# A change to a kernel

A Trainium2 kernel in Tile for eight cores. Each change is traced through the code before it is run; then its result is given, and at the end why.

## The inputs

From the reference program:

~~~python
D_MODEL = 2048
BATCH = 1
SEQ = 128
DEPTH = 1
DEC_BATCH = 1
DEC_SEQ = 128
PAST_LEN = 128
GRID_W = 64
NA_HEADS = 8
HEAD_DIM = 128
NA_WIDTH = NA_HEADS * HEAD_DIM
FOURIER_GROUPS = 4
FOURIER_GROUP_DIM = 256
FOURIER_WIDTH = FOURIER_GROUPS * FOURIER_GROUP_DIM
WIN_ROWS_MAX = 8
WIN_COLS = 16
N_GROUPS = 4
EXPERTS_PER_GROUP = 4
N_EXPERTS = N_GROUPS * EXPERTS_PER_GROUP
TOP_K_FINE = 2
EXPERT_HIDDEN = 512
N_MOD = 6
IN_WIDTH = FOURIER_WIDTH + 3 * NA_WIDTH + 2 * D_MODEL
Q_BLOCK = 128
EPS = 1e-6
NEG_INF = -1e30
kernel_name = "hybrid_fnet_natten_hmoe_diffusion_step"
_drawn_inputs = setup_float32
def setup_float32(seed: int = 0) -> dict:
    key = jax.random.key(0)
    ks = jax.random.split(key, 24)
    f32 = jnp.float32
    def nrm(k, shape, scale):
        return jax.random.normal(k, shape, f32) * scale
    cache_shape = (DEC_BATCH, DEPTH, PAST_LEN, NA_HEADS, HEAD_DIM)
    return {
        "x_prompt": nrm(ks[0], (BATCH, SEQ, D_MODEL), 1.0),
        "x_sample": nrm(ks[1], (DEC_BATCH, DEC_SEQ, D_MODEL), 1.0),
        "cache_k_ctx": nrm(ks[2], cache_shape, 1.0),
        "cache_v_ctx": nrm(ks[3], cache_shape, 1.0),
        "c": nrm(ks[4], (DEC_BATCH, D_MODEL), 1.0),
        "c_ctx": nrm(ks[5], (D_MODEL,), 1.0),
        "norm1_g": 1.0 + nrm(ks[6], (DEPTH, D_MODEL), 0.02),
        "norm2_g": 1.0 + nrm(ks[7], (DEPTH, D_MODEL), 0.02),
        "w_ada": nrm(ks[8], (DEPTH, D_MODEL, N_MOD * D_MODEL), 0.5 * D_MODEL ** -0.5),
        "b_ada": nrm(ks[9], (DEPTH, N_MOD * D_MODEL), 0.01),
        "w_in": nrm(ks[10], (DEPTH, D_MODEL, IN_WIDTH), D_MODEL ** -0.5),
        "b_in": nrm(ks[11], (DEPTH, IN_WIDTH), 0.01),
        "w_fourier": nrm(ks[12], (DEPTH, FOURIER_WIDTH, D_MODEL), FOURIER_WIDTH ** -0.5),
        "w_na_o": nrm(ks[13], (DEPTH, NA_WIDTH, D_MODEL), NA_WIDTH ** -0.5),
        "rpb": nrm(ks[14], (DEPTH, NA_HEADS, 2 * WIN_ROWS_MAX - 1, 2 * WIN_COLS - 1), 0.02),
        "w_out": nrm(ks[15], (DEPTH, D_MODEL, D_MODEL), D_MODEL ** -0.5),
        "w_router_group": nrm(ks[16], (DEPTH, D_MODEL, N_GROUPS), D_MODEL ** -0.5),
        "b_router_group": nrm(ks[17], (DEPTH, N_GROUPS), 0.01),
        "w_router_expert": nrm(ks[18], (DEPTH, D_MODEL, N_EXPERTS), D_MODEL ** -0.5),
        "b_router_expert": nrm(ks[19], (DEPTH, N_EXPERTS), 0.01),
        "w_exp_gate": nrm(ks[20], (DEPTH, N_EXPERTS, D_MODEL, EXPERT_HIDDEN), D_MODEL ** -0.5),
        "w_exp_up": nrm(ks[21], (DEPTH, N_EXPERTS, D_MODEL, EXPERT_HIDDEN), D_MODEL ** -0.5),
        "w_exp_down": nrm(ks[22], (DEPTH, N_EXPERTS, EXPERT_HIDDEN, D_MODEL), EXPERT_HIDDEN ** -0.5),
        "final_norm_g": 1.0 + nrm(ks[23], (D_MODEL,), 0.02),
    }
def setup_float32(seed=0):
    import zlib
    import numpy as np
    out = dict(_drawn_inputs(seed))
    spreads = {}
    factors = {'cache_k_ctx': 2.994,
     'norm1_g': 2.919,
     'norm2_g': 6.919,
     'b_ada': 4.295,
     'b_in': 6.191,
     'rpb': 8.0,
     'b_router_group': 8.0,
     'b_router_expert': 8.0,
     'final_norm_g': 2.877}
    for name, (base, spread) in spreads.items():
        noise = np.random.default_rng([zlib.crc32(name.encode()), seed]).standard_normal(out[name].shape)
        drawn = base * np.exp(spread * noise) if base else spread * noise
        out[name] = __import__('jax').numpy.asarray(drawn.astype(out[name].dtype))
    for name, factor in factors.items():
        out[name] = (out[name] * factor).astype(out[name].dtype)
    return out
def setup_inputs():
    return {k: jnp.asarray(v).astype(jnp.bfloat16) for k, v in setup_float32(0).items()}
~~~

## The kernel

This version passes the check below. Parts that the changes do not touch are left out, as marked.

~~~python
import numpy as np
import ml_dtypes
import concourse.bass as bass
from concourse.libnrt import TRN2_NUM_CORES_PER_NODE, PhysicalAddress, logical_to_physical_core_id
from concourse.replica_groups import get_dma_mask_from_physical
from concourse import mybir
BF = mybir.dt.bfloat16
F32 = mybir.dt.float32
F16 = mybir.dt.float16
I32 = mybir.dt.int32
AF = mybir.ActivationFunctionType
OP = mybir.AluOpType
AX = mybir.AxisListType
RG = [list(range(8))]
ALL = ("core_a", "core_b", "hbm")
D = 2048
CAP = 64
STEP = 64
EPS = 1e-6
DEPTH = 4
def input_shard_spec():
    return {
# ... lines 23 to 46 left out
    iota = np.broadcast_to(np.where(slot < STEP, slot - 256, 512)[None, :], (128, CAP))
# ... lines 48 to 54 left out
    pick = np.zeros((128, 40))
# ... lines 56 to 60 left out
        lo = (r % 2) * 128
# ... lines 62 to 65 left out
        np.concatenate(dft, axis=1).astype(np.float16),
    )
def kernel(tc, ins, outs):
    nc = tc.nc
    V, S, G, T = nc.vector, nc.scalar, nc.gpsimd, nc.tensor
# ... lines 71 to 80 left out
    ):
        def acc(shape, dt=F32):
            return pacc.tile(shape, dt, name="acc", tag="acc")
        def trp(shape, dt=BF):
            return ptr.tile(shape, dt, name="tr", tag="tr")
        def st(shape, dt, name):
            return sb.tile(shape, dt, name=name)
        def big(name, tag, dt=BF, n=4096):
            return sb.tile([128, n], dt, name=name, tag=tag, bufs=1)
        def t2(name):
            return sb.tile([128, 2, 256], F32, name=name, tag="t2", bufs=7)
        junk_ps = pjk.tile([128, 512], F32, name="junk_ps")
        def warm_pe(n, mov):
            for _ in range(n):
                T.matmul(out=junk_ps[:], lhsT=ident, rhs=mov, start=True, stop=True)
        wd_hist = []
        def wload(out, in_, cut=2):
            n = out.shape[1]
            for lo, hi in ((0, n * (cut - 1) // cut), (n * (cut - 1) // cut, n)):
                d = nc.sync.dma_start(out=out[:, lo:hi], in_=in_[:, lo:hi])
                if len(wd_hist) >= DEPTH:
                    tc.add_manual_dep(
                        d.ins, wd_hist[-DEPTH].ins.name,
                        mybir.DependencyInfo(mybir.DependencyClass.Sync, mybir.DependencyReason.DATA),
                        reason="throttle",
                    )
                wd_hist.append(d)
        def w8():
            return wp.tile([128, 4096], BF, name="w8", tag="w8", bufs=12)
        def bcast(c, k, dst, src):
            return c.remote_dma_broadcast_einops(dst, src, remote_sem=c.sems[k], repeat="R p f -> S p R f")
        def link(arm, src, dst):
            src, dst = (logical_to_physical_core_id(arm.logical - arm.logical % 8 + r) for r in (src, dst))
            return get_dma_mask_from_physical(src, dst), PhysicalAddress.from_phys(dst)
        def engines(arm, src, dst):
            return bin(link(arm, src, dst)[0]).count("1")
        def p2p(c, arm, peer, sem, out, in_):
            mask, to = link(arm, arm.logical % 8, peer)
            c.remote_dma(out, in_, remote_sem=sem, pid=to.pnc, routing_id=to.rid, dma_engine_mask=mask)
            return bin(mask).count("1")
        def to_rank0(c, arm, sem, slot, mine):
            rank = arm.logical % 8
            if rank:
                p2p(c, arm, 0, sem, slot(rank), mine)
            return 0 if rank else sum(engines(arm, r, 0) for r in range(1, 8))
        mod1 = st([128, 8, 2, 2, 2], F32, "mod1")
        bufA = st([128, 8, 512], BF, "bufA")
        rAll = st([128, 8, 47], F32, "rAll")
        fAll = bufA[:, :, 0:256].bitcast(F16)
        naAll = sb.tile([128, 8, 256], F16, name="naAll", tag="na", bufs=1)
        mAll = big("mAll", "eM", F16).rearrange("p (r f) -> p r f", r=8)
        pairIn = st([128, 5, 256], F16, "pairIn")
        C1 = tc.collective(replica_groups=RG, shared_outs=[mod1[:], naAll[:], mAll, fAll, rAll[:], pairIn[:]], sems=10)
        cc = C1.__enter__()
        cst = st([128, 684 + CAP], BF, "cst")
        c_in = st([128, 2, 16], BF, "c_in")
# ... lines 137 to 141 left out
        wload(x_sb[:, 1, :], ins["x_sample"][0])
        ident, tri, ones, flip = (cst[:, i * 128:(i + 1) * 128] for i in range(4))
        iota = cst[:, 512:512 + CAP]
        ebm = cst[:, 512 + CAP:640 + CAP].rearrange("p (b m) -> p b m", b=2)
        i4c = cst[:, 640 + CAP:644 + CAP]
        pick = cst[0:64, 644 + CAP:684 + CAP]
        b_in, b_ada = ins["b_in"], ins["b_ada"]
# ... lines 149 to 155 left out
        pad = st([128, 2, 2, 8], F32, "pad")
        mx = st([128, 2, 2, 8], F32, "mx")
        mi = st([128, 2, 2, 8], mybir.dt.uint32, "mi")
        V.memset(pad[:], -3.0e38)
        G.dma_start(out=rows[0:96, 0, :], in_=b_ada[0].rearrange("(r c) -> r c", c=128))
        G.tensor_tensor(out=warm[:], in0=warm[:], in1=mhalf[:], op=OP.pow)
# ... lines 162 to 164 left out
        def load_ada(s):
            t = w8().rearrange("p (j n) -> p j n", j=16)
            src = ins["w_ada"][0, :, 2048 * s:2048 * (s + 1)][:, bass.ds(pid * 256, 256)].rearrange("(p j) n -> p j n", p=128)
            for h in range(2):
                wload(t[:, h * 8:(h + 1) * 8], src[:, h * 8:(h + 1) * 8])
            wada[s] = t
# ... lines 171 to 175 left out
        brr = st([128, 20], BF, "brr")
        gfb = st([128, 256], BF, "gfb")
        wr = st([128, 2, 20], BF, "wr")
# ... lines 179 to 181 left out
        G.dma_start(out=rows[64:80, 1, :], in_=ins["norm1_g"][0].rearrange("(h c) -> h c", h=16))
        G.dma_start(out=rows[0:64, 1, :], in_=b_in[0].rearrange("(r c) -> r c", c=128))
        G.dma_start(out=rows[80:96, 1, :], in_=ins["norm2_g"][0].rearrange("(h c) -> h c", h=16))
        G.dma_start(out=cdf[:, 0:256], in_=dftc[:, 0:256])
        G.dma_start(out=cdf[:, 256:768], in_=dftc[:, 256:][:, bass.ds(pid * 512, 512)])
        G.dma_start(out=bvrow[:], in_=b_in[0:1, 3072:4096][:, bass.ds(two * 256, 256)])
        G.dma_start(out=kc_n[:], in_=ins["cache_k_ctx"][0, 0, :, 0, :])
# ... lines 189 to 205 left out
            src = w_in[0, bass.ds(par * 1024, 1024), 1024 * i:1024 * (i + 1)][:, bass.ds(two * 256, 256)].rearrange("(j p) n -> p j n", p=128)
            wload(t, src)
            wi[nm] = t
        nc.sync.dma_start(out=wr[:, :, 0:4], in_=ins["w_router_group"][0].rearrange("(h p) n -> p h n", h=2))
        nc.sync.dma_start(out=wr[:, :, 4:20], in_=ins["w_router_expert"][0].rearrange("(h p) n -> p h n", h=2))
        for i, nm in ((0, "ga"), (1, "gb")):
            t = w8().rearrange("p (j n) -> p j n", j=16)
            for h in range(2):
# ... lines 214 to 219 left out
        wload(wF, ins["w_fourier"][0].rearrange("(j p) n -> p j n", p=128))
        wN = fn[:, 2048:4096].rearrange("p (j n) -> p j n", j=8)
        wload(wN, ins["w_na_o"][0].rearrange("(j p) n -> p j n", p=128))
        nc.sync.dma_start(out=brr[:, 0:4], in_=ins["b_router_group"][0:1, :].broadcast_to([128, 4]))
        nc.sync.dma_start(out=brr[:, 4:20], in_=ins["b_router_expert"][0:1, :].broadcast_to([128, 16]))
        nc.sync.dma_start(out=gfb[:], in_=ins["final_norm_g"][:].unsqueeze(0).broadcast_to([128, 256]))
        for s in (3, 4, 2, 5):
            load_ada(s)
        wO = w8().rearrange("p (j n) -> p j n", j=16)
        src = ins["w_out"][0].rearrange("(j p) n -> p j n", p=128)
        for h in range(2):
            wload(wO[:, h * 8:(h + 1) * 8], src[:, h * 8:(h + 1) * 8])
        wg, wu = {}, {}
        def load_gu(name, dst, e):
            halves = []
            for h in range(2):
                t = w8().rearrange("p (j n) -> p j n", j=8)
                src = ins[name][0, e, 1024 * h:1024 * (h + 1), :].rearrange("(j p) n -> p j n", p=128)
                for i in range(2):
                    wload(t[:, i * 4:(i + 1) * 4], src[:, i * 4:(i + 1) * 4])
                halves.append(t)
            dst[e] = halves
# ... lines 242 to 248 left out
                cols = bass.ds((two + q) % 4 * 512, 512) if e else slice(q * 512, (q + 1) * 512)
                wload(t[:, q % 2], ins["w_exp_down"][0, e, :, cols].rearrange("(k p) n -> p k n", p=128), cut=4 if (e, q) == (1, 3) else 2)
                wdn[e, q] = t[:, q % 2]
        sh2r = st([128, 16, 128], F16, "sh2r")
        ind = st([128, 128], BF, "ind")
        mh = st([128, 16, 64], F16, "mh")
        cs = st([128, 2, 16], F16, "cs")
        S.activation(cs[:], c_in[:], AF.Silu)
        hT = big("hT", "eC", F16)
# ... lines 258 to 261 left out
        ident16 = st([128, 128], F16, "ident16")
        ident32 = st([128, 128], F32, "ident32")
# ... lines 264 to 286 left out
        modT = st([128, 6, 2, 2], F32, "modT")
        mod01 = st([128, 2, 2, 2], F32, "mod01")
        def ada(s, out):
            ps = trp([128, 2, 2], F32)
            for h in range(2):
                for j in range(16):
                    T.matmul(out=ps[:, h, :], lhsT=wada[s][:, j, h * 128:(h + 1) * 128], rhs=cs[:, :, j], start=(j == 0), stop=(j == 15))
            V.tensor_tensor(out=out, in0=ps[:], in1=rT[:, 8 + 2 * s:10 + 2 * s].unsqueeze(2).broadcast_to([128, 2, 2]), op=OP.add)
        ada(1, mod01[:, 1])
        ada(0, mod01[:, 0])
        inc = bcast(cc, 0, mod1[:].rearrange("p r s h b -> p r (s h b)"), mod01[:].rearrange("p s h b -> p (s h b)"))
        cc.wait_inc(cc.sems[0], inc, acquire=[mod1[:]])
        G.memset(mh[:], 0.0)
        G.memset(sh2r[:], 0.0)
        G.memset(ind[:], 0.0)
        xc = st([128, 2, 256], BF, "xc")
        V.tensor_copy(xc[:], x_sb[:, :, bass.ds(pid * 256, 256)])
        S.activation(warm[:], mhalf[:], AF.Exp)
# ... lines 305 to 315 left out
        V.tensor_scalar(out=hb[:], in0=rT[:, 4:8], scalar1=0.5, scalar2=None, op0=OP.mult)
# ... lines 317 to 334 left out
        def proj(nm, col):
            ps = acc([128, 256])
            for j in range(16):
                T.matmul(out=ps[:], lhsT=wi[nm][:, j, col * 128:(col + 1) * 128], rhs=hT[:, j, :], start=(j == 0), stop=(j == 15))
            return ps
        def evac(ps, out, bias, func=AF.Identity, scale=1.0):
            S.activation(out, ps[:], func, bias=bias, scale=scale)
        parts = sb.tile([128, 2048], F16, name="parts", tag="teT", bufs=1)
# ... lines 343 to 352 left out
        ps = acc([128, 2, 256])
# ... lines 354 to 364 left out
        for i, (lo, hi) in enumerate(((0, 2), (2, 4), (4, 5))):
            cc.wait_inc(cc.sems[7 + i], incs[i], acquire=[pairIn[:, lo:hi]])
        th = sb.tile([128, 2, 2, 256], F32, name="th", tag="ye", bufs=1)
        def gate(gi, h):
            evac(proj(("ga", "gb")[gi], h), th[:, gi, h, :], hb[:, 2 * gi + h:2 * gi + h + 1], AF.Tanh, 0.5)
# ... lines 370 to 377 left out
        Xf = sb.tile([128, 2, 256], F16, name="Xf", tag="Pw", bufs=1)
# ... lines 379 to 393 left out
        ps = trp([128, 128])
# ... lines 395 to 399 left out
        T.matmul(out=fl_ps[:], lhsT=flip, rhs=rpbw[:], start=True, stop=True)
# ... lines 401 to 406 left out
        cc.wait_inc(cc.sems[1], inc, acquire=[fAll])
        SC = 128 ** -0.5
# ... lines 409 to 434 left out
        V.tensor_tensor(out=v16[:], in0=own, in1=got, op=OP.add)
# ... lines 436 to 455 left out
        cc.wait_inc(cc.sems[2], inc, acquire=[naAll[:]])
        ps = trp([128, 128], F16)
        T.transpose(ps[:], kT[:, 0:128], ident16[:])
        S.activation(kv[:, 0, :], ps[:], AF.Copy)
        V.tensor_tensor(out=kv[:, 1:2, :], in0=own[:, 0:1], in1=got[:, 0:1], op=OP.add)
# ... lines 461 to 468 left out
        V.scalar_tensor_tensor(out=m1[:], in0=th[:, 0], scalar=1.0, in1=psA[:], op0=OP.add, op1=OP.mult)
        xcT = st([128, 2, 256], BF, "xcT")
        ps = trp([128, 2, 2, 128])
# ... lines 472 to 477 left out
        mT = st([128, 2, 256], F16, "mT")
# ... lines 479 to 484 left out
        yAll = sb.tile([128, 2, 8, 130], F32, name="yAll", tag="eC", bufs=1)
        kvAll = sb.tile([128, 2, 8, 128], BF, name="kvAll", tag="na", bufs=1)
        G.memset(yAll[:], 0.0)
        G.memset(kvAll[:], 0.0)
        G.tensor_copy(kvAll[:, :, 0, :], kv[:])
        ada(3, modT[:, 3])
        rpay = st([128, 47], F32, "rpay")
        V.memset(rpay[:, 42:43], 0.0)
        ps = trp([64, 1], F32)
        for b in range(2):
# ... lines 495 to 499 left out
        ps = acc([128, 2, 256])
# ... lines 501 to 503 left out
        S.activation(shB[:], ps[:], AF.Copy)
        cc.wait_inc(cc.sems[3], inc_m, acquire=[mAll])
        ada(4, modT[:, 4])
        G2 = st([128, 2, 2], F32, "G2")
        V.scalar_tensor_tensor(out=G2[:], in0=modT[:, 4], scalar=1.0, in1=rT[:, 20:22].unsqueeze(2).broadcast_to([128, 2, 2]), op0=OP.add, op1=OP.mult)
        ada(2, modT[:, 2])
        ga1h = st([128, 2, 2], F32, "ga1h")
        V.tensor_scalar(out=ga1h[:], in0=modT[:, 2], scalar1=0.5, scalar2=None, op0=OP.mult)
        ada(5, modT[:, 5])
        V.tensor_copy(rpay[:, 43:47], modT[:, 5].rearrange("p h b -> p (h b)"))
        x2T, xGT = t2("x2T"), t2("xGT")
        sq = st([128, 2, 256], BF, "sq")
        for h in range(2):
            psO = acc([128, 256])
            for j in range(16):
                T.matmul(out=psO[:], lhsT=wO[:, j, h * 128:(h + 1) * 128], rhs=mAll[:, j // 2, (j % 2) * 256:(j % 2 + 1) * 256], start=(j == 0), stop=(j == 15))
            for b in range(2):
                sl = slice(b * 128, (b + 1) * 128)
                V.scalar_tensor_tensor(out=x2T[:, h, sl], in0=psO[:, sl], scalar=ga1h[:, h, b:b + 1], in1=xcT[:, h, sl], op0=OP.mult, op1=OP.add)
                V.tensor_scalar(out=xGT[:, h, sl], in0=x2T[:, h, sl], scalar1=G2[:, h, b:b + 1], scalar2=None, op0=OP.mult)
            S.activation(sq[:, h, :], x2T[:, h, :], AF.Square)
        r_ps = trp([128, 2, 32], F32)
# ... lines 526 to 536 left out
            for b in range(2):
                T.transpose(xG_ps[:, b, h * 128:(h + 1) * 128], xGT[:, h, b * 128:(b + 1) * 128], ident32[:])
        S.activation(xGs[:], xG_ps[:], AF.Copy)
        x2 = sb.tile([128, 2, 2, 256], BF, name="x2", tag="t2", bufs=7)
        x2_ps = acc([128, 2, 256])
        for h in range(2):
            for b in range(2):
                T.transpose(x2_ps[:, b, h * 128:(h + 1) * 128], x2T[:, h, b * 128:(b + 1) * 128], ident32[:])
        S.activation(x2[:, :, 0, :], x2_ps[:], AF.Copy)
        V.tensor_tensor(out=x2[:, :, 1, :], in0=x2_ps[:], in1=x2[:, :, 0, :], op=OP.subtract)
        pick32 = st([64, 40], F32, "pick32")
        V.tensor_copy(pick32[:], pick)
        warm_pe(3, x2[:, 0].rearrange("p k f -> p (k f)"))
        cc.wait_inc(cc.sems[5], inc_r, acquire=[rAll[:]])
        sf = rAll[:, :, 0:42].rearrange("p r (b f) -> p b f r", b=2)
        rstd2 = st([128, 2, 1], F32, "rstd2")
        V.tensor_reduce(out=rstd2[:], in_=sf[:, :, 20:21, :], axis=AX.X, op=OP.add)
        V.tensor_scalar(out=rstd2[:], in0=rstd2[:], scalar1=1.0 / D, scalar2=EPS, op0=OP.mult, op1=OP.add)
        G.tensor_tensor(out=rstd2[:], in0=rstd2[:], in1=mhalf[:].unsqueeze(2), op=OP.pow)
        lwp = st([128, 1], F32, "lwp")
        V.tensor_reduce(out=lwp[:], in_=rAll[:, :, 42:43].rearrange("p r o -> p o r"), axis=AX.X, op=OP.add)
        lw_ps = trp([128, 2, 20], F32)
        T.matmul(out=lw_ps[:].rearrange("p b n -> p (b n)"), lhsT=lwp[0:64, :].broadcast_to([64, 128]), rhs=pick32[:], start=True, stop=True)
        raw = st([128, 2, 20], F32, "raw")
        V.tensor_reduce(out=raw[:], in_=sf[:, :, 0:20, :], axis=AX.X, op=OP.add)
        Lc = st([128, 2, 20], F32, "Lc")
        V.tensor_tensor(out=Lc[:], in0=lw_ps[:], in1=brr[:].unsqueeze(1).broadcast_to([128, 2, 20]), op=OP.add)
        S.activation(mh[:].rearrange("p (r h) m -> p r h m", h=2)[:, :, :, 32:34], rAll[:, :, 43:47].rearrange("p r (h b) -> p r h b", h=2), AF.Copy)
        C1.__exit__(None, None, None)
        for q in range(4):
            ps = trp([64, 4, 128], F32)
            for i in range(4):
                T.matmul(out=ps[:, i, :], lhsT=mh[:, 4 * q + i, :], rhs=ident16[:], start=True, stop=True)
            S.activation(sh2r[0:64, 4 * q:4 * q + 4, :], ps[:], AF.Copy)
        rx = big("rx", "eM", n=2048).rearrange("p (e r f) -> p e r f", e=2, r=8)
        teR = sb.tile([128, 8, 256], BF, name="teR", tag="teT", bufs=1)
        C2 = tc.collective(replica_groups=RG, shared_outs=[teR[:], rx[:, 0], rx[:, 1], yAll[:], kvAll[:]], sems=10)
        c2 = C2.__enter__()
        L = st([128, 2, 20], F32, "L")
        for b in range(2):
            V.scalar_tensor_tensor(out=L[:, b, :], in0=raw[:, b, :], scalar=rstd2[:, b, :], in1=Lc[:, b, :], op0=OP.mult, op1=OP.add)
            V.tensor_copy(pad[:, 0, b, 0:4], L[:, b, 0:4])
        hs = st([128, 2, 256], F16, "hs")
        for b in range(2):
            S.activation(xGs[:, b, :], xGs[:, b, :], AF.Copy, scale=rstd2[:, b, :])
            G.tensor_tensor(out=hs[:, b, :], in0=xGs[:, b, :], in1=shB[:, b, :], op=OP.add)
        warm_pe(4, x2[:, 0].rearrange("p k f -> p (k f)"))
        for b in range(2):
            V.max(out=mx[:, 0, b, :], in_=pad[:, 0, b, :])
            V.max_index(out=mi[:, 0, b, :], in_max=mx[:, 0, b, :], in_values=pad[:, 0, b, :])
        ohg = st([128, 2, 4], F32, "ohg")
        i4b = i4c.unsqueeze(1).broadcast_to([128, 2, 4])
        V.tensor_tensor(out=ohg[:], in0=i4b, in1=mi[:, 0, :, 0:1].broadcast_to([128, 2, 4]), op=OP.is_equal)
        fm = st([128, 2, 4, 4], F32, "fm")
        V.tensor_tensor(out=fm[:], in0=L[:, :, 4:20].rearrange("p b (g e) -> p b e g", g=4), in1=ohg[:].unsqueeze(2).broadcast_to([128, 2, 4, 4]), op=OP.mult)
        V.tensor_reduce(out=pad[:, 1, :, 0:4], in_=fm[:], axis=AX.X, op=OP.add)
        for b in range(2):
            V.max(out=mx[:, 1, b, :], in_=pad[:, 1, b, :])
            V.max_index(out=mi[:, 1, b, :], in_max=mx[:, 1, b, :], in_values=pad[:, 1, b, :])
        oh1 = st([128, 2, 4], F32, "oh1")
        V.tensor_tensor(out=oh1[:], in0=i4b, in1=mi[:, 1, :, 0:1].broadcast_to([128, 2, 4]), op=OP.is_equal)
        oh2 = st([128, 2, 4], F32, "oh2")
        V.tensor_tensor(out=oh2[:], in0=i4b, in1=mi[:, 1, :, 1:2].broadcast_to([128, 2, 4]), op=OP.is_equal)
        sel = st([128, 2, 4], F32, "sel")
        V.tensor_tensor(out=sel[:], in0=oh1[:], in1=oh2[:], op=OP.add)
        sel16 = st([128, 2, 4, 4], BF, "sel16")
        V.tensor_tensor(out=sel16[:], in0=sel[:].unsqueeze(2).broadcast_to([128, 2, 4, 4]), in1=ohg[:].unsqueeze(3).broadcast_to([128, 2, 4, 4]), op=OP.mult)
        self_ = sel16[:].rearrange("p b g e -> p b (g e)")
        pos_ps = trp([128, 3, 16], F32)
        T.matmul(out=pos_ps[:, 0, :], lhsT=tri, rhs=self_[:, 0, :], start=True, stop=True)
        T.matmul(out=pos_ps[:, 1, :], lhsT=tri, rhs=self_[:, 1, :], start=True, stop=False)
        T.matmul(out=pos_ps[:, 1, :], lhsT=ones, rhs=self_[:, 0, :], start=False, stop=True)
        T.matmul(out=pos_ps[:, 2, :], lhsT=ones, rhs=self_[:, 0, :], start=True, stop=False)
        T.matmul(out=pos_ps[:, 2, :], lhsT=ones, rhs=self_[:, 1, :], start=False, stop=True)
        P0 = st([128, 2, 2, CAP], BF, "P0")
        def onehot(P):
            V.tensor_tensor(out=P[:], in0=iota.unsqueeze(1).unsqueeze(1).broadcast_to([128, 2, 2, CAP]), in1=posm[:].unsqueeze(3).broadcast_to([128, 2, 2, CAP]), op=OP.is_equal)
        posa = st([128, 2, 16], F32, "posa")
        V.scalar_tensor_tensor(out=posa[:], in0=self_, scalar=-256.0, in1=pos_ps[:, 0:2, :], op0=OP.mult, op1=OP.add)
        def dispatch(c, k):
            Pw = sb.tile([128, 2, 8, 2, CAP], BF, name="Pw", tag="Pw", bufs=1)
            tps = [acc([128, 512]) for _ in range(4)]
            for b in range(2):
                V.tensor_tensor(out=Pw[:, b].rearrange("p r e c -> p (r e) c"), in0=iota.unsqueeze(1).broadcast_to([128, 16, CAP]), in1=posa[:, b].unsqueeze(2).broadcast_to([128, 16, CAP]), op=OP.is_equal)
                for i in range(4):
                    T.matmul(out=tps[i][:], lhsT=hs[:, b, (i % 2) * 128:(i % 2 + 1) * 128], rhs=Pw[:, b, 4 * (i // 2):4 * (i // 2) + 4].rearrange("p r e c -> p (r e c)"), start=(b == 0), stop=(b == 1))
            dsp = sb.tile([128, 8, 2, 2 * CAP], BF, name="dsp", tag="eB", bufs=1)
            for i in range(4):
                o = dsp[:, 4 * (i // 2):4 * (i // 2) + 4, i % 2, :]
                p = tps[i][:].rearrange("p (r f) -> p r f", r=4)
                if i % 2:
                    S.activation(o, p, AF.Copy)
                else:
                    V.tensor_copy(o, p)
            inc = c.remote_dma_broadcast_einops(teR[:], dsp[:].rearrange("p r h f -> p r (h f)"), remote_sem=c.sems[k], rearrange="R P S F -> S P R F")
            c.wait_inc(c.sems[k], inc, acquire=[teR[:]])
            return Pw
        Pw = dispatch(c2, 9)
        posm = st([128, 2, 2], F32, "posm")
        mine = bass.ds(pid * 2, 2)
        V.scalar_tensor_tensor(out=posm[:], in0=self_[:, :, mine], scalar=-256.0, in1=pos_ps[:, 0:2, mine], op0=OP.mult, op1=OP.add)
        onehot(P0)
        lgd = st([128, 2, 5], F32, "lgd")
        V.tensor_tensor(out=lgd[:, :, 0:4], in0=L[:, :, 0:4], in1=mx[:, 0, :, 0:1].broadcast_to([128, 2, 4]), op=OP.subtract)
        V.tensor_tensor(out=lgd[:, :, 4:5], in0=mx[:, 1, :, 1:2], in1=mx[:, 1, :, 0:1], op=OP.subtract)
        eg = st([128, 2, 5], F32, "eg")
        S.activation(eg[:], lgd[:], AF.Exp)
        psel = st([128, 2, 1], F32, "psel")
        V.tensor_reduce(out=psel[:], in_=eg[:, :, 0:4], axis=AX.X, op=OP.add)
        den = st([128, 2, 1], F32, "den")
        ex = st([128, 2, 1], F32, "ex")
        V.scalar_tensor_tensor(out=den[:], in0=eg[:, :, 4:5], scalar=1.0, in1=psel[:], op0=OP.add, op1=OP.mult)
        V.reciprocal(den[:], den[:])
        V.tensor_tensor(out=ex[:], in0=eg[:, :, 4:5], in1=den[:], op=OP.mult)
        c1 = st([128, 2, 4], F32, "c1")
        V.tensor_tensor(out=c1[:], in0=oh1[:], in1=den[:].broadcast_to([128, 2, 4]), op=OP.mult)
        c2_ = st([128, 2, 4], F32, "c2")
        V.tensor_tensor(out=c2_[:], in0=oh2[:], in1=ex[:].broadcast_to([128, 2, 4]), op=OP.mult)
        V.tensor_tensor(out=c1[:], in0=c1[:], in1=c2_[:], op=OP.add)
        cf = st([128, 2, 4, 4], F32, "cf")
        V.tensor_tensor(out=cf[:], in0=c1[:].unsqueeze(2).broadcast_to([128, 2, 4, 4]), in1=ohg[:].unsqueeze(3).broadcast_to([128, 2, 4, 4]), op=OP.mult)
# ... lines 658 to 660 left out
        V.tensor_reduce(out=cnt[:], in_=pos_ps[:, 2, :], axis=AX.X, op=OP.max)
        cnti = st([128, 1], I32, "cnti")
        V.tensor_copy(cnti[:], cnt[:])
        def moe(P, Pw, c, ks, base, first):
            ind_ps = trp([64, 128], F32)
            for b in range(2):
                T.matmul(out=ind_ps[:], lhsT=ebm[:, b, :], rhs=P[:, b].rearrange("p e c -> p (e c)"), start=(b == 0), stop=(b == 1))
            S.activation(ind[32:34, :], ind_ps[32:34, :], AF.Copy)
            if first:
                S.activation(warm[:], mhalf[:], AF.Silu)
            PwT = bufA[:].rearrange("p r (e b t) -> p e r b t", e=2, b=2)
            PwR = sb.tile([128, 2, 8, CAP], BF, name="PwR", tag="PwR", bufs=1)
# ... lines 673 to 677 left out
            hid = sb.tile([128, 2, 4, CAP], BF, name="hid", tag="hid", bufs=1)
            ye = sb.tile([128, 2, 8, 128], BF, name="ye", tag="ye", bufs=1)
            GA = sb.tile([128, 2, 8, 128], F16, name="GA", tag="eA", bufs=1)
            wsl = sb.tile([128, 2], F32, name="wsl", tag="wsl", bufs=1)
            def gates_of_slots(e):
                for i in range(2):
                    ps = acc([128, 512])
                    for h in range(2):
                        T.matmul(out=ps[h * CAP:(h + 1) * CAP, :], lhsT=ind[:, e * CAP:(e + 1) * CAP], rhs=sh2r[:, 8 * i + h:8 * i + 8:2, :], start=True, stop=True)
                    S.activation(GA[:, e, 4 * i:4 * i + 4, :], ps[:], AF.Copy)
            def weights_of_slots():
                ps = trp([128, 2], F32)
                for e in range(2):
                    for h in range(2):
                        for b in range(2):
                            T.matmul(out=ps[h * CAP:(h + 1) * CAP, e:e + 1], lhsT=P[:, b, e, :], rhs=cmy[:, b, e:e + 1], start=(b == 0), stop=(b == 1))
                V.tensor_copy(wsl[:], ps[:])
            def turn(e):
                for b in range(2):
                    ps = trp([128, 8, 128])
                    for r in range(8):
                        for h in range(2):
                            T.transpose(ps[h * CAP:(h + 1) * CAP, r, :], PwR[:, b, r, :] if e else Pw[:, b, r, 0, :], ident)
                    S.activation(PwT[:, e, :, b, :], ps[:], AF.Copy)
            def expert_in(e, nm, w):
                ps = acc([128, 4, CAP])
                for j in range(16):
                    for hb_ in range(4):
                        T.matmul(out=ps[:, hb_, :], lhsT=w[e][j // 8][:, j % 8, hb_ * 128:(hb_ + 1) * 128], rhs=teR[:, j // 2, (j % 2) * 128 + e * CAP:(j % 2) * 128 + (e + 1) * CAP], start=(j == 0 and hb_ == 0), stop=(j == 15 and hb_ == 3))
                return ps
            def glu(e, pg, pu):
                sg = sb.tile([128, 4, CAP], F32, name="sg", tag="sg", bufs=2)
                S.activation(sg[:], pg[:], AF.Silu)
                V.tensor_tensor(out=hid[:, e], in0=sg[:], in1=pu[:], op=OP.mult)
            def expert_out(e):
                for q in range(4):
                    yps = trp([128, 2, 128], F32)
                    for k in range(4):
                        for h in range(2):
                            T.matmul(out=yps[h * CAP:(h + 1) * CAP], lhsT=hid[:, e, k, :], rhs=wdn[e, q][:, k, :].rearrange("p (d h c) -> p d h c", d=2, h=2)[:, :, h, :], start=(k == 0), stop=(k == 3))
                    here = bass.ds((two + q) % 4 * 2, 2) if e else slice(2 * q, 2 * q + 2)
                    there = slice(2 * q, 2 * q + 2) if first else here
                    V.scalar_tensor_tensor(out=ye[:, e, there, :], in0=yps[:], scalar=wsl[:, e:e + 1], in1=GA[:, e, here, :], op0=OP.mult, op1=OP.mult)
            def send(e):
                inc = c.remote_dma_broadcast_einops(rx[:, e], ye[:, e], remote_sem=c.sems[ks[e]], rearrange="R P S F -> S P R F")
                c.wait_inc(c.sems[ks[e]], inc, acquire=[rx[:, e]])
            psM = []
            def combine(e, lo=0, hi=8):
                for b in range(2):
                    for r in range(lo, hi):
                        for h in range(2):
                            T.matmul(out=psM[b][h][:], lhsT=PwT[h * CAP:(h + 1) * CAP, e, r, b, :], rhs=rx[h * CAP:(h + 1) * CAP, e, r, :], start=False, stop=(e == 1 and r == 7))
# ... lines 730 to 774 left out
        def finish(c, k0, src, first):
            fm_ = yAll[:, :, 0] if first else t2("fmine")[:, :, 0:130]
            jk = sb.tile([128, 128], BF, name="jk", tag="jk", bufs=1)
# ... lines 778 to 794 left out
            rstd3 = sb.tile([128, 2], F32, name="rstd3", tag="rstd3", bufs=1)
# ... lines 796 to 805 left out
        def keep(p):
            t = t2("x3")
            for b in range(2):
                for h in range(2):
                    S.activation(t[:, b, h * 128:(h + 1) * 128], p[b][h][:], AF.Copy)
            return t
# ... lines 812 to 816 left out
        with tc.If(most > STEP):
            for i in range(3):
                xh = sb.tile([128, 2, 2, 256], BF, name="xh", tag="t2", bufs=7)
# ... lines 820 to 830 left out
~~~

## The check

Each version is built for the chip and then run in the instruction-level simulator with its race detector on. The run must end, and the outputs must be finite and agree with the reference within bounds. A version can fail by a data race, a semaphore race, a deadlock, NaN or inf, wrong values, a read of memory that it has not written, or a refusal by the build. The simulator fills memory that was never written with NaN and refuses most reads of bytes that still belong to an earlier tile. Tile gives a tile its slot at its first write; tiles of one tag take their slots in the order in which the code first writes them, while other ready work may be reordered; a deadlock over slots is found when the kernel is built. The race detector takes semaphore waits and drains, with what follows from them, as order. Queue order serves between TensorE's matmuls and transposes, except in the row-tile case below; on another engine it does not order a compute instruction's write after an earlier compute instruction's read, whatever the distance. It also counts as data races, when nothing orders them, two engines on one PSUM bank and 32-partition quadrant, reads included; two matmuls from different row tiles of one tiling mode into one bank and quadrant; and two Pool instructions in which different Q7 cores both read or both write the same 16 partitions, the cores being counted from each operand's start partition. A wait on an engine's compute instruction covers its earlier compute instructions. Most reads of SBUF or PSUM bytes last written under another tensor's name are refused, padding included.

## Change 1, to the kernel above

~~~diff
--- before.py
+++ after.py
@@ -125,12 +125,13 @@
             return 0 if rank else sum(engines(arm, r, 0) for r in range(1, 8))
         mod1 = st([128, 8, 2, 2, 2], F32, "mod1")
         bufA = st([128, 8, 512], BF, "bufA")
-        rAll = st([128, 8, 47], F32, "rAll")
+        rAll = st([128, 8, 43], F32, "rAll")
+        gAll = st([2, 8, 256], F16, "gAll")
         fAll = bufA[:, :, 0:256].bitcast(F16)
         naAll = sb.tile([128, 8, 256], F16, name="naAll", tag="na", bufs=1)
         mAll = big("mAll", "eM", F16).rearrange("p (r f) -> p r f", r=8)
         pairIn = st([128, 5, 256], F16, "pairIn")
-        C1 = tc.collective(replica_groups=RG, shared_outs=[mod1[:], naAll[:], mAll, fAll, rAll[:], pairIn[:]], sems=10)
+        C1 = tc.collective(replica_groups=RG, shared_outs=[mod1[:], naAll[:], mAll, fAll, rAll[:], gAll[:], pairIn[:]], sems=10)
         cc = C1.__enter__()
         cst = st([128, 684 + CAP], BF, "cst")
         c_in = st([128, 2, 16], BF, "c_in")
@@ -142,6 +143,8 @@
         wload(x_sb[:, 1, :], ins["x_sample"][0])
         ident, tri, ones, flip = (cst[:, i * 128:(i + 1) * 128] for i in range(4))
         iota = cst[:, 512:512 + CAP]
+        iota16 = st([128, CAP], F16, "iota16")
+        G.tensor_copy(iota16[:], iota)
         ebm = cst[:, 512 + CAP:640 + CAP].rearrange("p (b m) -> p b m", b=2)
         i4c = cst[:, 640 + CAP:644 + CAP]
         pick = cst[0:64, 644 + CAP:684 + CAP]
@@ -206,8 +209,8 @@
             src = w_in[0, bass.ds(par * 1024, 1024), 1024 * i:1024 * (i + 1)][:, bass.ds(two * 256, 256)].rearrange("(j p) n -> p j n", p=128)
             wload(t, src)
             wi[nm] = t
-        nc.sync.dma_start(out=wr[:, :, 0:4], in_=ins["w_router_group"][0].rearrange("(h p) n -> p h n", h=2))
-        nc.sync.dma_start(out=wr[:, :, 4:20], in_=ins["w_router_expert"][0].rearrange("(h p) n -> p h n", h=2))
+        nc.sync.dma_start(out=wr[:, :, 16:20], in_=ins["w_router_group"][0].rearrange("(h p) n -> p h n", h=2))
+        nc.sync.dma_start(out=wr[:, :, 0:16], in_=ins["w_router_expert"][0].rearrange("(h p) n -> p h n", h=2))
         for i, nm in ((0, "ga"), (1, "gb")):
             t = w8().rearrange("p (j n) -> p j n", j=16)
             for h in range(2):
@@ -220,15 +223,16 @@
         wload(wF, ins["w_fourier"][0].rearrange("(j p) n -> p j n", p=128))
         wN = fn[:, 2048:4096].rearrange("p (j n) -> p j n", j=8)
         wload(wN, ins["w_na_o"][0].rearrange("(j p) n -> p j n", p=128))
-        nc.sync.dma_start(out=brr[:, 0:4], in_=ins["b_router_group"][0:1, :].broadcast_to([128, 4]))
-        nc.sync.dma_start(out=brr[:, 4:20], in_=ins["b_router_expert"][0:1, :].broadcast_to([128, 16]))
+        nc.sync.dma_start(out=brr[:, 16:20], in_=ins["b_router_group"][0:1, :].broadcast_to([128, 4]))
+        nc.sync.dma_start(out=brr[:, 0:16], in_=ins["b_router_expert"][0:1, :].broadcast_to([128, 16]))
         nc.sync.dma_start(out=gfb[:], in_=ins["final_norm_g"][:].unsqueeze(0).broadcast_to([128, 256]))
-        for s in (3, 4, 2, 5):
+        for s in (3, 4, 2):
             load_ada(s)
         wO = w8().rearrange("p (j n) -> p j n", j=16)
         src = ins["w_out"][0].rearrange("(j p) n -> p j n", p=128)
         for h in range(2):
             wload(wO[:, h * 8:(h + 1) * 8], src[:, h * 8:(h + 1) * 8])
+        load_ada(5)
         wg, wu = {}, {}
         def load_gu(name, dst, e):
             halves = []
@@ -249,9 +253,7 @@
                 cols = bass.ds((two + q) % 4 * 512, 512) if e else slice(q * 512, (q + 1) * 512)
                 wload(t[:, q % 2], ins["w_exp_down"][0, e, :, cols].rearrange("(k p) n -> p k n", p=128), cut=4 if (e, q) == (1, 3) else 2)
                 wdn[e, q] = t[:, q % 2]
-        sh2r = st([128, 16, 128], F16, "sh2r")
-        ind = st([128, 128], BF, "ind")
-        mh = st([128, 16, 64], F16, "mh")
+        ind = st([2, 128], BF, "ind")
         cs = st([128, 2, 16], F16, "cs")
         S.activation(cs[:], c_in[:], AF.Silu)
         hT = big("hT", "eC", F16)
@@ -296,9 +298,6 @@
         ada(0, mod01[:, 0])
         inc = bcast(cc, 0, mod1[:].rearrange("p r s h b -> p r (s h b)"), mod01[:].rearrange("p s h b -> p (s h b)"))
         cc.wait_inc(cc.sems[0], inc, acquire=[mod1[:]])
-        G.memset(mh[:], 0.0)
-        G.memset(sh2r[:], 0.0)
-        G.memset(ind[:], 0.0)
         xc = st([128, 2, 256], BF, "xc")
         V.tensor_copy(xc[:], x_sb[:, :, bass.ds(pid * 256, 256)])
         S.activation(warm[:], mhalf[:], AF.Exp)
@@ -488,7 +487,7 @@
         G.memset(kvAll[:], 0.0)
         G.tensor_copy(kvAll[:, :, 0, :], kv[:])
         ada(3, modT[:, 3])
-        rpay = st([128, 47], F32, "rpay")
+        rpay = st([128, 43], F32, "rpay")
         V.memset(rpay[:, 42:43], 0.0)
         ps = trp([64, 1], F32)
         for b in range(2):
@@ -509,17 +508,23 @@
         ada(2, modT[:, 2])
         ga1h = st([128, 2, 2], F32, "ga1h")
         V.tensor_scalar(out=ga1h[:], in0=modT[:, 2], scalar1=0.5, scalar2=None, op0=OP.mult)
-        ada(5, modT[:, 5])
-        V.tensor_copy(rpay[:, 43:47], modT[:, 5].rearrange("p h b -> p (h b)"))
+        raw = st([128, 2, 24], F32, "raw")
+        Lc = st([128, 2, 24], F32, "Lc")
+        V.memset(raw[:], 0.0)
+        V.memset(Lc[:], -3.0e38)
+        pick32 = st([64, 40], F32, "pick32")
+        V.tensor_copy(pick32[:], pick)
         x2T, xGT = t2("x2T"), t2("xGT")
         sq = st([128, 2, 256], BF, "sq")
-        for h in range(2):
-            psO = acc([128, 256])
-            for j in range(16):
-                T.matmul(out=psO[:], lhsT=wO[:, j, h * 128:(h + 1) * 128], rhs=mAll[:, j // 2, (j % 2) * 256:(j % 2 + 1) * 256], start=(j == 0), stop=(j == 15))
+        psO = [acc([128, 256]) for _ in range(2)]
+        for lo, hi in ((0, 8), (8, 12), (12, 16)):
+            for h in range(2):
+                for j in range(lo, hi):
+                    T.matmul(out=psO[h][:], lhsT=wO[:, j, h * 128:(h + 1) * 128], rhs=mAll[:, j // 2, (j % 2) * 256:(j % 2 + 1) * 256], start=(j == 0), stop=(j == 15))
+        for h in range(2):
             for b in range(2):
                 sl = slice(b * 128, (b + 1) * 128)
-                V.scalar_tensor_tensor(out=x2T[:, h, sl], in0=psO[:, sl], scalar=ga1h[:, h, b:b + 1], in1=xcT[:, h, sl], op0=OP.mult, op1=OP.add)
+                V.scalar_tensor_tensor(out=x2T[:, h, sl], in0=psO[h][:, sl], scalar=ga1h[:, h, b:b + 1], in1=xcT[:, h, sl], op0=OP.mult, op1=OP.add)
                 V.tensor_scalar(out=xGT[:, h, sl], in0=x2T[:, h, sl], scalar1=G2[:, h, b:b + 1], scalar2=None, op0=OP.mult)
             S.activation(sq[:, h, :], x2T[:, h, :], AF.Square)
         r_ps = trp([128, 2, 32], F32)
@@ -537,68 +542,62 @@
             for b in range(2):
                 T.transpose(xG_ps[:, b, h * 128:(h + 1) * 128], xGT[:, h, b * 128:(b + 1) * 128], ident32[:])
         S.activation(xGs[:], xG_ps[:], AF.Copy)
+        ada(5, modT[:, 5])
+        gpay = st([2, 256], F16, "gpay")
+        ps = trp([2, 256], F32)
+        for h in range(2):
+            T.matmul(out=ps[:, h * 128:(h + 1) * 128], lhsT=modT[:, 5, h, :], rhs=ident32[:], start=True, stop=True)
+        S.activation(gpay[:], ps[:], AF.Copy)
+        inc_g = bcast(cc, 4, gAll[:], gpay[:])
         x2 = sb.tile([128, 2, 2, 256], BF, name="x2", tag="t2", bufs=7)
         x2_ps = acc([128, 2, 256])
         for h in range(2):
             for b in range(2):
                 T.transpose(x2_ps[:, b, h * 128:(h + 1) * 128], x2T[:, h, b * 128:(b + 1) * 128], ident32[:])
         S.activation(x2[:, :, 0, :], x2_ps[:], AF.Copy)
-        V.tensor_tensor(out=x2[:, :, 1, :], in0=x2_ps[:], in1=x2[:, :, 0, :], op=OP.subtract)
-        pick32 = st([64, 40], F32, "pick32")
-        V.tensor_copy(pick32[:], pick)
-        warm_pe(3, x2[:, 0].rearrange("p k f -> p (k f)"))
         cc.wait_inc(cc.sems[5], inc_r, acquire=[rAll[:]])
         sf = rAll[:, :, 0:42].rearrange("p r (b f) -> p b f r", b=2)
+        lwp = st([128, 1], F32, "lwp")
+        V.tensor_reduce(out=lwp[:], in_=rAll[:, :, 42:43].rearrange("p r o -> p o r"), axis=AX.X, op=OP.add)
+        lw_ps = trp([128, 2, 20], F32)
+        T.matmul(out=lw_ps[:].rearrange("p b n -> p (b n)"), lhsT=lwp[0:64, :].broadcast_to([64, 128]), rhs=pick32[:], start=True, stop=True)
         rstd2 = st([128, 2, 1], F32, "rstd2")
         V.tensor_reduce(out=rstd2[:], in_=sf[:, :, 20:21, :], axis=AX.X, op=OP.add)
         V.tensor_scalar(out=rstd2[:], in0=rstd2[:], scalar1=1.0 / D, scalar2=EPS, op0=OP.mult, op1=OP.add)
         G.tensor_tensor(out=rstd2[:], in0=rstd2[:], in1=mhalf[:].unsqueeze(2), op=OP.pow)
-        lwp = st([128, 1], F32, "lwp")
-        V.tensor_reduce(out=lwp[:], in_=rAll[:, :, 42:43].rearrange("p r o -> p o r"), axis=AX.X, op=OP.add)
-        lw_ps = trp([128, 2, 20], F32)
-        T.matmul(out=lw_ps[:].rearrange("p b n -> p (b n)"), lhsT=lwp[0:64, :].broadcast_to([64, 128]), rhs=pick32[:], start=True, stop=True)
-        raw = st([128, 2, 20], F32, "raw")
-        V.tensor_reduce(out=raw[:], in_=sf[:, :, 0:20, :], axis=AX.X, op=OP.add)
-        Lc = st([128, 2, 20], F32, "Lc")
-        V.tensor_tensor(out=Lc[:], in0=lw_ps[:], in1=brr[:].unsqueeze(1).broadcast_to([128, 2, 20]), op=OP.add)
-        S.activation(mh[:].rearrange("p (r h) m -> p r h m", h=2)[:, :, :, 32:34], rAll[:, :, 43:47].rearrange("p r (h b) -> p r h b", h=2), AF.Copy)
+        V.tensor_reduce(out=raw[:, :, 0:20], in_=sf[:, :, 0:20, :], axis=AX.X, op=OP.add)
+        V.tensor_tensor(out=Lc[:, :, 0:20], in0=lw_ps[:], in1=brr[:].unsqueeze(1).broadcast_to([128, 2, 20]), op=OP.add)
+        cc.wait_inc(cc.sems[4], inc_g, acquire=[gAll[:]])
         C1.__exit__(None, None, None)
-        for q in range(4):
-            ps = trp([64, 4, 128], F32)
-            for i in range(4):
-                T.matmul(out=ps[:, i, :], lhsT=mh[:, 4 * q + i, :], rhs=ident16[:], start=True, stop=True)
-            S.activation(sh2r[0:64, 4 * q:4 * q + 4, :], ps[:], AF.Copy)
         rx = big("rx", "eM", n=2048).rearrange("p (e r f) -> p e r f", e=2, r=8)
         teR = sb.tile([128, 8, 256], BF, name="teR", tag="teT", bufs=1)
         C2 = tc.collective(replica_groups=RG, shared_outs=[teR[:], rx[:, 0], rx[:, 1], yAll[:], kvAll[:]], sems=10)
         c2 = C2.__enter__()
-        L = st([128, 2, 20], F32, "L")
+        L = st([128, 2, 24], F32, "L")
         for b in range(2):
             V.scalar_tensor_tensor(out=L[:, b, :], in0=raw[:, b, :], scalar=rstd2[:, b, :], in1=Lc[:, b, :], op0=OP.mult, op1=OP.add)
-            V.tensor_copy(pad[:, 0, b, 0:4], L[:, b, 0:4])
         hs = st([128, 2, 256], F16, "hs")
         for b in range(2):
             S.activation(xGs[:, b, :], xGs[:, b, :], AF.Copy, scale=rstd2[:, b, :])
             G.tensor_tensor(out=hs[:, b, :], in0=xGs[:, b, :], in1=shB[:, b, :], op=OP.add)
-        warm_pe(4, x2[:, 0].rearrange("p k f -> p (k f)"))
-        for b in range(2):
-            V.max(out=mx[:, 0, b, :], in_=pad[:, 0, b, :])
-            V.max_index(out=mi[:, 0, b, :], in_max=mx[:, 0, b, :], in_values=pad[:, 0, b, :])
+        warm_pe(5, mT[:].rearrange("p h t -> p (h t)"))
+        for b in range(2):
+            V.max(out=mx[:, 0, b, :], in_=L[:, b, 16:24])
+            V.max_index(out=mi[:, 0, b, :], in_max=mx[:, 0, b, :], in_values=L[:, b, 16:24])
         ohg = st([128, 2, 4], F32, "ohg")
         i4b = i4c.unsqueeze(1).broadcast_to([128, 2, 4])
         V.tensor_tensor(out=ohg[:], in0=i4b, in1=mi[:, 0, :, 0:1].broadcast_to([128, 2, 4]), op=OP.is_equal)
         fm = st([128, 2, 4, 4], F32, "fm")
-        V.tensor_tensor(out=fm[:], in0=L[:, :, 4:20].rearrange("p b (g e) -> p b e g", g=4), in1=ohg[:].unsqueeze(2).broadcast_to([128, 2, 4, 4]), op=OP.mult)
+        V.tensor_tensor(out=fm[:], in0=L[:, :, 0:16].rearrange("p b (g e) -> p b e g", g=4), in1=ohg[:].unsqueeze(2).broadcast_to([128, 2, 4, 4]), op=OP.mult)
         V.tensor_reduce(out=pad[:, 1, :, 0:4], in_=fm[:], axis=AX.X, op=OP.add)
         for b in range(2):
             V.max(out=mx[:, 1, b, :], in_=pad[:, 1, b, :])
             V.max_index(out=mi[:, 1, b, :], in_max=mx[:, 1, b, :], in_values=pad[:, 1, b, :])
-        oh1 = st([128, 2, 4], F32, "oh1")
-        V.tensor_tensor(out=oh1[:], in0=i4b, in1=mi[:, 1, :, 0:1].broadcast_to([128, 2, 4]), op=OP.is_equal)
-        oh2 = st([128, 2, 4], F32, "oh2")
-        V.tensor_tensor(out=oh2[:], in0=i4b, in1=mi[:, 1, :, 1:2].broadcast_to([128, 2, 4]), op=OP.is_equal)
+        oh12 = st([128, 2, 2, 4], F32, "oh12")
+        oh1, oh2 = oh12[:, :, 0], oh12[:, :, 1]
+        V.tensor_tensor(out=oh12[:], in0=i4c.unsqueeze(1).unsqueeze(1).broadcast_to([128, 2, 2, 4]), in1=mi[:, 1, :, 0:2].unsqueeze(3).broadcast_to([128, 2, 2, 4]), op=OP.is_equal)
         sel = st([128, 2, 4], F32, "sel")
-        V.tensor_tensor(out=sel[:], in0=oh1[:], in1=oh2[:], op=OP.add)
+        V.tensor_tensor(out=sel[:], in0=oh1, in1=oh2, op=OP.add)
         sel16 = st([128, 2, 4, 4], BF, "sel16")
         V.tensor_tensor(out=sel16[:], in0=sel[:].unsqueeze(2).broadcast_to([128, 2, 4, 4]), in1=ohg[:].unsqueeze(3).broadcast_to([128, 2, 4, 4]), op=OP.mult)
         self_ = sel16[:].rearrange("p b g e -> p b (g e)")
@@ -608,16 +607,17 @@
         T.matmul(out=pos_ps[:, 1, :], lhsT=ones, rhs=self_[:, 0, :], start=False, stop=True)
         T.matmul(out=pos_ps[:, 2, :], lhsT=ones, rhs=self_[:, 0, :], start=True, stop=False)
         T.matmul(out=pos_ps[:, 2, :], lhsT=ones, rhs=self_[:, 1, :], start=False, stop=True)
+        V.tensor_tensor(out=x2[:, :, 1, :], in0=x2_ps[:], in1=x2[:, :, 0, :], op=OP.subtract)
         P0 = st([128, 2, 2, CAP], BF, "P0")
         def onehot(P):
             V.tensor_tensor(out=P[:], in0=iota.unsqueeze(1).unsqueeze(1).broadcast_to([128, 2, 2, CAP]), in1=posm[:].unsqueeze(3).broadcast_to([128, 2, 2, CAP]), op=OP.is_equal)
-        posa = st([128, 2, 16], F32, "posa")
+        posa = st([128, 2, 16], F16, "posa")
         V.scalar_tensor_tensor(out=posa[:], in0=self_, scalar=-256.0, in1=pos_ps[:, 0:2, :], op0=OP.mult, op1=OP.add)
         def dispatch(c, k):
             Pw = sb.tile([128, 2, 8, 2, CAP], BF, name="Pw", tag="Pw", bufs=1)
             tps = [acc([128, 512]) for _ in range(4)]
             for b in range(2):
-                V.tensor_tensor(out=Pw[:, b].rearrange("p r e c -> p (r e) c"), in0=iota.unsqueeze(1).broadcast_to([128, 16, CAP]), in1=posa[:, b].unsqueeze(2).broadcast_to([128, 16, CAP]), op=OP.is_equal)
+                V.tensor_tensor(out=Pw[:, b].rearrange("p r e c -> p (r e) c"), in0=iota16[:].unsqueeze(1).broadcast_to([128, 16, CAP]), in1=posa[:, b].unsqueeze(2).broadcast_to([128, 16, CAP]), op=OP.is_equal)
                 for i in range(4):
                     T.matmul(out=tps[i][:], lhsT=hs[:, b, (i % 2) * 128:(i % 2 + 1) * 128], rhs=Pw[:, b, 4 * (i // 2):4 * (i // 2) + 4].rearrange("p r e c -> p (r e c)"), start=(b == 0), stop=(b == 1))
             dsp = sb.tile([128, 8, 2, 2 * CAP], BF, name="dsp", tag="eB", bufs=1)
@@ -637,7 +637,7 @@
         V.scalar_tensor_tensor(out=posm[:], in0=self_[:, :, mine], scalar=-256.0, in1=pos_ps[:, 0:2, mine], op0=OP.mult, op1=OP.add)
         onehot(P0)
         lgd = st([128, 2, 5], F32, "lgd")
-        V.tensor_tensor(out=lgd[:, :, 0:4], in0=L[:, :, 0:4], in1=mx[:, 0, :, 0:1].broadcast_to([128, 2, 4]), op=OP.subtract)
+        V.tensor_tensor(out=lgd[:, :, 0:4], in0=L[:, :, 16:20], in1=mx[:, 0, :, 0:1].broadcast_to([128, 2, 4]), op=OP.subtract)
         V.tensor_tensor(out=lgd[:, :, 4:5], in0=mx[:, 1, :, 1:2], in1=mx[:, 1, :, 0:1], op=OP.subtract)
         eg = st([128, 2, 5], F32, "eg")
         S.activation(eg[:], lgd[:], AF.Exp)
@@ -649,9 +649,9 @@
         V.reciprocal(den[:], den[:])
         V.tensor_tensor(out=ex[:], in0=eg[:, :, 4:5], in1=den[:], op=OP.mult)
         c1 = st([128, 2, 4], F32, "c1")
-        V.tensor_tensor(out=c1[:], in0=oh1[:], in1=den[:].broadcast_to([128, 2, 4]), op=OP.mult)
+        V.tensor_tensor(out=c1[:], in0=oh1, in1=den[:].broadcast_to([128, 2, 4]), op=OP.mult)
         c2_ = st([128, 2, 4], F32, "c2")
-        V.tensor_tensor(out=c2_[:], in0=oh2[:], in1=ex[:].broadcast_to([128, 2, 4]), op=OP.mult)
+        V.tensor_tensor(out=c2_[:], in0=oh2, in1=ex[:].broadcast_to([128, 2, 4]), op=OP.mult)
         V.tensor_tensor(out=c1[:], in0=c1[:], in1=c2_[:], op=OP.add)
         cf = st([128, 2, 4, 4], F32, "cf")
         V.tensor_tensor(out=cf[:], in0=c1[:].unsqueeze(2).broadcast_to([128, 2, 4, 4]), in1=ohg[:].unsqueeze(3).broadcast_to([128, 2, 4, 4]), op=OP.mult)
@@ -665,7 +665,7 @@
             ind_ps = trp([64, 128], F32)
             for b in range(2):
                 T.matmul(out=ind_ps[:], lhsT=ebm[:, b, :], rhs=P[:, b].rearrange("p e c -> p (e c)"), start=(b == 0), stop=(b == 1))
-            S.activation(ind[32:34, :], ind_ps[32:34, :], AF.Copy)
+            S.activation(ind[:], ind_ps[0:2, :], AF.Copy)
             if first:
                 S.activation(warm[:], mhalf[:], AF.Silu)
             PwT = bufA[:].rearrange("p r (e b t) -> p e r b t", e=2, b=2)
@@ -683,7 +683,7 @@
                 for i in range(2):
                     ps = acc([128, 512])
                     for h in range(2):
-                        T.matmul(out=ps[h * CAP:(h + 1) * CAP, :], lhsT=ind[:, e * CAP:(e + 1) * CAP], rhs=sh2r[:, 8 * i + h:8 * i + 8:2, :], start=True, stop=True)
+                        T.matmul(out=ps[h * CAP:(h + 1) * CAP, :], lhsT=ind[:, e * CAP:(e + 1) * CAP], rhs=gAll[:, 4 * i:4 * i + 4, h * 128:(h + 1) * 128], start=True, stop=True)
                     S.activation(GA[:, e, 4 * i:4 * i + 4, :], ps[:], AF.Copy)
             def weights_of_slots():
                 ps = trp([128, 2], F32)
@@ -711,7 +711,7 @@
                 V.tensor_tensor(out=hid[:, e], in0=sg[:], in1=pu[:], op=OP.mult)
             def expert_out(e):
                 for q in range(4):
-                    yps = trp([128, 2, 128], F32)
+                    yps = trp([128, 2, 128], F32) if e else acc([128, 2, 128])
                     for k in range(4):
                         for h in range(2):
                             T.matmul(out=yps[h * CAP:(h + 1) * CAP], lhsT=hid[:, e, k, :], rhs=wdn[e, q][:, k, :].rearrange("p (d h c) -> p d h c", d=2, h=2)[:, :, h, :], start=(k == 0), stop=(k == 3))
~~~

### Trace

1. Hunks, in order.
- `rAll` shrinks from 47 to 43 columns. New `gAll` [2, 8, 256] F16 joins `shared_outs`.
- New `iota16` F16 is copied from `iota` by GpSimd.
- `wr` and `brr` hold experts in 0:16 and groups in 16:20.
- `load_ada(5)` moves behind `wO` in tag `w8`.
- `sh2r`, `mh` and three memsets go, and `ind` becomes [2, 128].
- `rpay` has 43 columns; `raw` and `Lc` have 24, preset; `pick32` moves up.
- `psO` becomes two `acc` tiles with interleaved loops.
- `ada(5)` moves down, followed by `gpay`, a broadcast on `cc.sems[4]` and its wait.
- `L` has 24 columns; the group max reads `L[:, b, 16:24]`; `warm_pe(5, mT)`; `oh12` merges two tiles.
- The `x2` residual moves after `pos_ps`; `posa` is F16.
- `ind` comes from `ind_ps[0:2]`; the gates matmul reads `gAll`; `yps` for e = 0 uses `acc`.

2. Space. Per partition, `gAll` adds 4096 bytes, `gpay` 512 and `iota16` 128. `sh2r` (4096) and `mh` (2048) go. The sum falls, so space is no issue.

3. Does anything read `iota16` or its source too early? `G.tensor_copy(iota16[:], iota)` covers all 64 columns. The load of `cst` is in left-out lines beside its creation, so the order of load and copy is not printed. Values are slot-256, that is -256..-193, exact in BF16 and in F16. Both operands are in SBUF, which suits GpSimd.

4. Is F16 enough for `posa`? An unselected token has a count from 0 to 255; a selected one has -256 + count, at least -256. F16 holds every integer to 2048, so `is_equal` against `iota16` gives the same one-hot. The largest unselected value does not meet a slot, because every slot is negative.

5. Router order. `wr[:, :, 16:20]` and `brr[:, 16:20]` carry groups; `wr[:, :, 0:16]` and `brr[:, 0:16]` carry experts. `fm` reads `L[:, :, 0:16]`, `lgd` reads `L[:, :, 16:20]`. The 20 columns reach `raw` through `sf[:, :, 0:20, :]`. The shift term passes through `pick32`, whose constants are left out; it fills [2, 20] beside `brr` in whatever order `wr` supplied, provided it picks columns one to one.

6. Padding of the maximum. `V.memset(raw[:], 0.0)` and `V.memset(Lc[:], -3.0e38)` write all 24 columns, then 0:20 are overwritten. For 20:24, `L` = 0 * rstd2 - 3.0e38, finite. `V.max` over 16:24 sees four real values and four floors, and indices 0..3 match `i4c`. `lgd` stops at 20, so no floor reaches the exponential. `pad[:, 1]` still has its memset.

7. `oh12`. Dimensions are p, b, k, e: `i4c` broadcast to [128, 2, 2, 4] against `mi[:, 1, :, 0:2].unsqueeze(3)`. k = 0 is the first index, k = 1 the second; `oh1` and `oh2` are slices [128, 2, 4], and the printed uses dropped `[:]`. Equal.

8. `psO`. For h = 0, j runs 0..7, then h = 1 the same, then 8..11, then 12..15. `start` is set once per tile at j = 0, `stop` at j = 15. Could one start clear the other's sum? The Trainium skill's PSUM page says a first matmul clears the written bits of its whole bank and quadrants, so sharing would lose sums; two live tiles get separate banks, and each is its own `acc` tile. At least four `acc` slots exist because `dispatch` holds four `tps`. The Vector reads follow both groups.

9. Weight slots. The loads run 3, 4, 2, `wO`, 5, and uses run 3, 4, 2, `wO`, 5. The twelfth `w8` tile after `wada[5]` needs its release, and that needs only `ada(5)`, written before any expert matmul. `ada(5)` waits for no expert weight, so no cycle closes.

10. Gate rows. `lhsT=modT[:, 5, h, :]` is [128, 2] F32 and `ident32` [128, 128] F32, giving [2, 128]: row b, column f. `ada(5, modT[:, 5])` writes it first. The second start clears bits only, and nothing accumulates there. `gpay` is filled over 256 columns. `bcast` with "R p f -> S p R f" has p = 2, R = 8, f = 256, matching `gAll`.

11. Is `cc.sems[4]` free? Printed indices are 0, 1, 2, 3, 5 and 7 to 9. The six old shared outputs are all waited on by those, so 4 has no visible user. The send precedes the wait on `sems[5]` and depends only on local data, so ranks cannot block one another. `wait_inc(cc.sems[4], inc_g, acquire=[gAll[:]])` stands before `C1.__exit__`; the reads in `moe` come later and no tile reuses the bytes.

12. Gates matmul. Old `sh2r[:, 8*i+h:8*i+8:2]` ran over ranks 4i..4i+3 at half h; `gAll[:, 4*i:4*i+4, h*128:(h+1)*128]` is the same set, 512 columns, one bank. Contraction is over partitions 0:2 on both operands, and both halves use row tile 0, outputs at 0 and 64. BF16 against F16 was already the pair.

13. Does `ind_ps[0:2]` hold the indicator formerly taken from rows 32:34? `ebm[:, b, :]` has 64 columns and is built in left-out `_consts` lines, unchanged by the diff. If only column 32 + b were set, the gates would become zero and the values wrong. The printed lines show no such thing. All of the smaller `ind` is written by the Copy, so the lost memset exposes nothing.

14. Late residual. `x2_ps` stays in one `acc` slot until the subtract; no `acc` tile is requested between them, and `tps` comes after. The subtract reads what ScalarE's Copy wrote, so the two engines' reads of that bank are ordered.

15. `warm_pe(5, mT...)` streams 512 F16 columns of a tile already sent as `mAll`'s share; `junk_ps` has TensorE as its only user.

16. `yps` for e = 0 in `acc`: `psM` is filled in left-out lines, so its slots there cannot be counted. Each `yps` is released by its `scalar_tensor_tensor`, and shape and bank size match the old tag.

17. Weighing. No printed line leaves a race, an unwritten read or an open wait. The riskiest new access is `gAll` in `moe`, closed by the wait on `cc.sems[4]`. What remains is the unseen `ebm` columns (wrong values) and `acc` pressure in `moe` (deadlock). The forecast is that the version passes.

Verdict before the run: it passes the check (chance of passing: 75 in 100).

### Result

The version passed the check.

## Why change 1 passed

A near version read memory that it had not written, or went out of bounds:

~~~text
concourse.bass_interp.WorkerFailure: Worker process crashed during simulation: 2 (exit code 1), 4 (exit code 1), 5 (exit code 1), 7 (exit code 1), 8 (exit code 1)
Worker 2 raised RuntimeError: Attempt to read data for sbuf tensor x2_1418 (id: 115) accessed memory that's partially uninitialized
(The other workers' errors are in this exception's `raised`, and on stderr.)
~~~

From that version to this one:

~~~diff
--- before.py
+++ after.py
@@ -581,5 +581,5 @@
             S.activation(xGs[:, b, :], xGs[:, b, :], AF.Copy, scale=rstd2[:, b, :])
             G.tensor_tensor(out=hs[:, b, :], in0=xGs[:, b, :], in1=shB[:, b, :], op=OP.add)
-        warm_pe(4, x2[:, 0].rearrange("p k f -> p (k f)"))
+        warm_pe(5, mT[:].rearrange("p h t -> p (h t)"))
         for b in range(2):
             V.max(out=mx[:, 0, b, :], in_=L[:, b, 16:24])
~~~

The easiest place to break was the residual's move. `V.tensor_tensor(out=x2[:, :, 1, :], ...)`, the printed writer of half of `x2`, now stands after the `pos_ps` matmuls. In the old kernel `warm_pe(3, x2[:, 0]...)` and `warm_pe(4, x2[:, 0]...)` both came after it, and that order protected them.

`x2` is [128, 2, 2, 256], so `x2[:, 0]` takes both halves of batch 0: 512 columns, of which only 256 (`x2[:, 0, 0, :]`) are written by `S.activation(x2[:, :, 0, :], x2_ps[:], AF.Copy)`.

The change removes the three-matmul warm-up and feeds the other from `mT[:].rearrange("p h t -> p (h t)")`, also 512 columns. No printed line then reads the residual before the subtract.

The near version differs only in that call, `warm_pe(4, x2[:, 0]...)`. Its message names `x2_1418` as "partially uninitialized", which fits the missing half; the reading instruction is not named, but that call is all that differs from the version that passed, so its matmuls are the reader. The rule comes from the check: memory never written may not be read by a plain matmul such as these. A write later in the code cannot supply an earlier read, even one whose product is discarded. The lines that fill `mT` are left out; the pass shows it was filled.

On a chip. No chip run of this version is shown, and a pass in the simulator leaves that open.

The trace in hindsight. Steps 14 and 15 held the two halves of the deciding point without joining them. Step 14 followed the late subtract for its `acc` slot and bank order, not for who reads `x2[:, :, 1, :]` before it. Step 15 checked the new operand `mT`, not why `x2` could no longer serve. Step 17 named `gAll` as the riskiest access; that wait does close it, but the near run failed at `x2`.

The result settles step 13's doubt over `ind_ps[0:2]`, step 16's over `acc` slots, step 3's over the load of `cst`, and the column order of `pick32` in step 5, as far as the simulator's check goes. Those four, and step 15's "already sent as `mAll`'s share", rested on left-out lines.

To carry over. When a change moves a write later in the code, list every read of those bytes between the old and new places, including warm-up matmuls whose results are thrown away, and check that each one was removed or given an operand already written in full.
